# A change to a kernel

A Trainium2 kernel in raw Bass. Each change is traced through the code before it is run; then its result is given, and at the end why.

## The inputs

From the reference program:

~~~python
D_MODEL = 1024
BATCH = 1
SEQ = 256
DEPTH = 2
CHUNK = 64
PLE_DIM = 256
N_A = DEPTH // 2
N_B = DEPTH - N_A
POOL_WINDOWS = (2, 4, 8, 16)
N_POOL_GROUPS = len(POOL_WINDOWS)
POOL_GROUP_DIM = D_MODEL // N_POOL_GROUPS
POOL_WMAX = max(POOL_WINDOWS)
SB_HEADS = 16
SB_HEAD_DIM = D_MODEL // SB_HEADS
SB_SCALE = SB_HEAD_DIM ** -0.5
Q_BLOCK = 128
EPS = 1e-6
MLA_HEADS = 8
MLA_NOPE = 64
MLA_ROPE = 32
MLA_V = 64
MLA_QK = MLA_NOPE + MLA_ROPE
MLA_Q_RANK = 256
MLA_KV_RANK = 128
ROPE_THETA = 10000.0
MOBA_HEADS = 8
MOBA_HEAD_DIM = 64
MOBA_W = MOBA_HEADS * MOBA_HEAD_DIM
MOBA_BLOCK = 256
MOBA_TOPK = 3
MOBA_Q_CHUNK = 16
S5_GROUP = 16
S5_GROUPS = D_MODEL // S5_GROUP
S5_STATE = 64
S5_CHUNK = 128
DT_MIN = 1e-3
DT_MAX = 1e-1
D_FF = 4 * D_MODEL
N_EVEN = (DEPTH + 1) // 2
N_ODD = DEPTH // 2
IN_SIZES = [MLA_Q_RANK, MLA_KV_RANK, MLA_ROPE, MOBA_W, MOBA_W, MOBA_W]
IN_COLS = sum(IN_SIZES)
IN_SPLITS = [int(v) for v in np.cumsum(IN_SIZES)[:-1]]
def setup_inputs(seed=0):
    out = dict(first_inputs(seed))
    for name, value in second_inputs(seed + 1).items():
        if name != "x":
            out[name + "_2"] = value
    return out
def setup_inputs(seed=0):
    import zlib
    import numpy as np
    out = dict(_drawn_inputs(seed))
    spreads = {}
    factors = {'a_norm': 2.715,
     'a_scale': 3.822,
     'kv_norm': 5.144,
     'k_norm': 8.0,
     'b_norm': 5.034,
     'b_q_norm': 8.0,
     'mix_norm_g_2': 6.69,
     'g_cq_2': 8.0,
     'g_ckv_2': 8.0,
     'g_qn_mla_2': 8.0,
     'g_kn_mla_2': 8.0,
     'g_qn_moba_2': 8.0,
     'g_kn_moba_2': 8.0,
     'lam_re_2': 64.0,
     'lam_im_2': 34.816,
     'log_dt_2': 39.88,
     'b_re_2': 46.808,
     'b_im_2': 50.288,
     'c_re_2': 48.664,
     'c_im_2': 51.8,
     'ffn_norm_g_2': 8.0}
    for name, (base, spread) in spreads.items():
        noise = np.random.default_rng([zlib.crc32(name.encode()), seed]).standard_normal(out[name].shape)
        drawn = base * np.exp(spread * noise) if base else spread * noise
        out[name] = __import__('jax').numpy.asarray(drawn.astype(out[name].dtype))
    for name, factor in factors.items():
        out[name] = (out[name] * factor).astype(out[name].dtype)
    return out
~~~

## The kernel

This version passes the check below. Parts that the changes do not touch are left out, as marked.

~~~python
from contextlib import ExitStack
import concourse.bass as bass
from concourse import mybir
F32 = mybir.dt.float32
BF16 = mybir.dt.bfloat16
ALU = mybir.AluOpType
ACT = mybir.ActivationFunctionType
AX_X = mybir.AxisListType.X
P = 128
S, D = 256, 1024
NT = S // P
KC = D // P
EPS = 1e-6
WINDOWS = (2, 4, 8, 16)
RING = 5
# ... lines 16 to 18 left out
MH, MQK, MNOPE, MROPE = 8, 96, 64, 32
G, GI, GP = 64, 16, 64
L = 8
NC = S // L
FB = 8
# ... lines 24 to 38 left out
def constants():
# ... lines 40 to 62 left out
        pool[:, g, 256:384] = m[P:, P:]
# ... lines 64 to 70 stand in the diff
            bank = self.banks[self.turn % len(self.banks)]
            self.turn += 1
        q = len(self.bank)
        assert name not in self.at, name
# ... lines 75 to 85 stand in the diff
            u.add((stage, nb, t), freed_by)
# ... lines 87 to 133 left out
    for kind in ("moba", "mla"):
# ... lines 135 to 167 left out
    u.banks, u.turn = [4, 5, 6, 7], 0
# ... lines 169 to 186 left out
    u.banks, u.turn = list(range(8)), 4
# ... lines 188 to 218 left out
    for name, reader in (("inject", ("inject", 3)), ("taps", ("fir", 3)), ("readout", ("state_out", 3))):
# ... lines 220 to 226 left out
def mlp_loads(w, add, cols, layer):
    w1, w2 = w["w_ff1_2"][layer], w["w_ff2_2"][layer]
    for i in range(FB + 2):
        if i < FB:
            add(("f1", layer, i), [(0, cols(w1, 512 * i, 512 * i + 512))], (("f1", layer, i), 0, 1))
        if layer == 0 and i == 1:
            add("rawB", [(1024 * n, w[b][0].rearrange("g p i -> g (p i)")) for n, b in
                         enumerate(("b_re_2", "b_im_2", "b_re_2"))], ("bcT", 3))
            add("rawC", [(GP * n, w[c][0]) for n, c in enumerate(("c_re_2", "c_im_2", "c_re_2"))], ("bcT", 7))
# ... lines 236 to 248 stand in the diff
    blocks = loads(w)
    slot = {name: n % RING for n, (name, _, _) in enumerate(blocks)}
    landed = {}
    for n, (name, parts, _) in enumerate(blocks):
        before = landed[blocks[n - RING][0]] if n >= RING else 0
        landed[name] = before + 16 * len(parts)
    done = u.done
    with ExitStack() as ctx:
# ... lines 257 to 260 left out
        ps = [ctx.enter_context(nc.psum_tensor(f"bank{i}", [P, 512], F32)) for i in range(8)]
# ... lines 262 to 265 left out
        work = sb("work", [P, 12288])
# ... lines 267 to 291 left out
        gain_gi = sb("gain_gi", [P, G])
        log_dt = sb("log_dt", [G, 2])
        block_landed = [sem(f"block_landed{i}") for i in range(RING)]
# ... lines 295 to 311 left out
        chunked = [sem("chunked_a"), sem("chunked_b")]
# ... lines 313 to 316 left out
        def weights(name, k, n, at=0):
            return ring[:, slot[name], at:at + k * n].rearrange("p (k n) -> p k n", k=k)
        def tok(at, n=D):
# ... lines 320 to 323 left out
        q_tok, k_tok, v_tok, z_tok = (tok(2048 * n) for n in range(4))
# ... lines 325 to 340 left out
        probsT = aux[:, 4352:5504].rearrange("p (b n) -> p b n", b=3)
# ... lines 342 to 344 left out
        taps = aux[:, 5120:6144]
# ... lines 346 to 364 left out
# ... lines 365 to 381 stand in the diff
                    if name == "rawC":
                        dst = ring[0:rows, slot[name], 0:3072].rearrange("p (o r c) -> p r o c", o=GI, r=3)[:, at // GP]
# ... lines 384 to 406 stand in the diff
                    if ready:
                        ready(k)
                    for cc in range(2):
                        c = 2 * k + cc
                        if c < chunks:
                            for t in range(NT):
                                last = pe.transpose(b[0:width, cc * S + t * P:cc * S + t * P + P],
                                                    src[:, t, c * width:(c + 1) * width], ident)
                    last.then_inc(pe_done, 1)
            def product(stage, nb, name, stationary, k_chunks, width=512, turned_by=None, at=0):
                weights_here(name)
                wv = weights(name, k_chunks, width if at is None else width, 0) if at == 0 else at
# ... lines 419 to 425 stand in the diff
                    last.then_inc(pe_done, 1)
# ... lines 427 to 438 stand in the diff
                    for t in range(NT):
# ... lines 440 to 451 stand in the diff
# ... lines 452 to 488 left out
            turn("b", x, ready=x_gated(0))
# ... lines 490 to 501 stand in the diff
# ... lines 502 to 510 left out
                    pe.matmul(b[:, S:S + P], bf[:, 0, :], bf[:, 1, :], start=False, stop=False,
                              skip_group_check=True).then_inc(pe_done, 1)
# ... lines 513 to 519 stand in the diff
                    pe.matmul(b[:, S:S + P], tneg, sps[:, n % 3, S:S + P], start=False, stop=True,
                              skip_group_check=True).then_inc(pe_done, 1)
# ... lines 522 to 553 left out
            for kind in ("moba", "mla"):
# ... lines 555 to 557 left out
# ... lines 558 to 564 stand in the diff
# ... lines 565 to 598 left out
            def mlp(layer, ready):
                turn(("ffn", layer), x, ready=ready)
                acc = [ps[k] for k in range(4)]
                for i in range(FB + 2):
# ... lines 603 to 619 left out
                    if i >= 2:
# ... lines 621 to 623 left out
                        for t in range(NT):
                            for nb in range(2):
# ... lines 626 to 632 left out
                                if n == FB - 1:
                                    last.then_inc(pe_done, 1)
# ... lines 635 to 641 stand in the diff
                        last = pe.transpose(b[:, (q % 8) * G:(q % 8) * G + G],
                                            pw[:, q, :, :].rearrange("p r c -> p (r c)"), ident[0:G, 0:G])
                    last.then_inc(pe_done, 1)
                for k in range(8):
# ... lines 646 to 650 left out
                    for i in range(8):
# ... lines 652 to 654 left out
                        last = pe.transpose(b[:, i * G:(i + 1) * G], v[:, n, GP * swapped:GP * swapped + P],
# ... lines 656 to 670 stand in the diff
                                     readout[:, g, 0:L, :].rearrange("p k o -> p (k o)"),
# ... lines 672 to 683 stand in the diff
                    last = pe.transpose(b[:, g * NC:(g + 1) * NC], xg[:, f].rearrange("p j i -> p (j i)"),
                                        ident[0:NC, 0:NC])
                last.then_inc(pe_done, 1)
# ... lines 687 to 701 left out
            for n in range(4):
# ... lines 703 to 706 left out
                for fl in range(2):
# ... lines 708 to 710 left out
                    for k in range(L):
# ... lines 712 to 718 stand in the diff
# ... lines 719 to 725 left out
                last.then_inc(pe_done, 1)
            for n in range(4):
                b = begin(("state_outT", n))
                emptied(("state_out", 2 * (n // 2) + 1))
# ... lines 730 to 750 stand in the diff
                act.activation(dst, b[:, :] if src is None else src, func, scale=scale).then_inc(act_emptied, 1)
            def turned_out(stage, pairs, units=(1, 3), width=P):
                for k in units:
# ... lines 754 to 763 left out
# ... lines 764 to 773 stand in the diff
                             1.0 if m is None else rstd[:, m, t:t + 1], func)
            act.dma_start(x[:, :, :], w["x"].rearrange("b (t p) n -> p (b t) n", p=P)).then_inc(x_landed, 16)
            act.dma_start(cst[:, :], w["tables"]).then_inc(tables_landed, 16)
            act.dma_start(vrows[:, :], w["vecs"]).then_inc(vecs_landed, 16)
# ... lines 778 to 786 stand in the diff
# ... lines 787 to 798 left out
            def gate(name):
                b = filled(name)
# ... lines 801 to 813 stand in the diff
                tokens_out("k", nb, k_tok, 1)
# ... lines 815 to 822 left out
            for i in range(NH + 3):
# ... lines 824 to 830 stand in the diff
                if 2 <= i < NH + 2:
                    n = i - 2
                    b = filled(("loga", n))
                    act.activation(sticks[:, n % 3, :], b[:, 0:384], ACT.Exp).then_inc(act_emptied, 1)
# ... lines 835 to 838 left out
            for nb in range(2):
# ... lines 840 to 851 stand in the diff
# ... lines 852 to 862 left out
            for n, kind in enumerate(("moba", "mla")):
                moba = kind == "moba"
                tq, tk = turned_qk[kind]
                for which, dst, name in (("q", tq, "qn_" + kind), ("k", tk, "kn_" + kind)):
                    turned_out(which + kind, [(dst, name, True)], units=(1,) if moba else (1, 3),
# ... lines 868 to 876 stand in the diff
                                   accum_out=den[:, n, i, 1:2]).then_inc(act_emptied, 1)
            turned_out("o2", [(hT, None, False)])
            def mlp(layer, m):
# ... lines 880 to 896 stand in the diff
                    if layer == 0 and i == 1:
                        for k in range(3):
                            q = min(8, 20 - 8 * k)
                            copy_out(("powT", k), powT[:, 8 * k:8 * k + q, :].rearrange("p q g -> p (q g)"),
                                     bank(("powT", k))[:, 0:q * G])
# ... lines 902 to 921 stand in the diff
                b = filled(("inject", n))
                act.activation(states[:, 0, 1:NC + 1, 16 * n:16 * n + 16], b[:, :].rearrange("p (g c) -> p c g", g=16),
                               ACT.Copy).then_inc(act_emptied, 1)
            for n in range(4):
                copy_out(("injectx", n), states[:, 1, 1 + 8 * n:9 + 8 * n, :].rearrange("p c g -> p (c g)"))
            for n in range(4):
                b = filled(("state_out", n))
# ... lines 929 to 935 stand in the diff
                for t in range(NT):
                    gate((("gate", hh), 0, t))
# ... lines 938 to 954 stand in the diff
                    for n, (dst, name, one) in enumerate(pairs):
# ... lines 956 to 959 left out
                        for cc in range(min(2, chunks - 2 * k)):
                            c = 2 * k + cc
                            ins = dve.tensor_scalar(dst[0:width, c, :], b[0:width, cc * S:cc * S + S],
# ... lines 963 to 985 stand in the diff
                for t in range(NT):
                    b = filled(("mixed", nb, t))
                    emptied(("za", nb, t))
                    dve.tensor_tensor(h[:, t, nb * 512:(nb + 1) * 512], b[:, :], z_tok[:, t, nb * 512:(nb + 1) * 512],
                                      ALU.mult).then_inc(dve_emptied, 1)
# ... lines 991 to 995 left out
            def gate_in(name, t, nb, other, free):
# ... lines 997 to 1000 left out
# ... lines 1001 to 1007 stand in the diff
                dve.tensor_tensor(xs, xs, s, ALU.add).then_inc(x_updated, 1)
# ... lines 1009 to 1014 left out
            def norm_heads(buf, n, width):
                sq = squares[:, 0:n * width].rearrange("p (n c) -> p n c", n=n)
                k = headnorms[0] = headnorms[0] + 1
# ... lines 1018 to 1024 stand in the diff
            emptied(("k", 1, 1))
# ... lines 1026 to 1030 left out
            emptied(("zb", 1, 1))
# ... lines 1032 to 1038 stand in the diff
                    k = (i - 3) // 4
                    b = filled(("stick_out", k))
                    hv, zv = (a[:, :, 256 * k:256 * k + 256].rearrange("p t (n d) -> p n t d", d=HD) for a in (h, z_tok))
                    dve.tensor_tensor(hv, b[:, :].rearrange("p (n t d) -> p n t d", n=4, t=NT), zv, ALU.mult)\
                        .then_inc(dve_emptied, 1)
# ... lines 1044 to 1087 left out
            for n, kind in enumerate(("moba", "mla")):
# ... lines 1089 to 1093 left out
                for i in range(MH + 3):
# ... lines 1095 to 1102 left out
                    if i >= 3 and (i - 3) % 4 == 3:
# ... lines 1104 to 1107 left out
                        at = (512 if moba else 0) + 256 * k
# ... lines 1109 to 1116 left out
            def s5_powers():
                tau = 2 * np.pi
                c1 = 6.28125
                c2 = float(np.float32(np.round((tau - c1) * 2 ** 20) / 2 ** 20))
# ... lines 1121 to 1128 stand in the diff
                link(dve.tensor_scalar(lam[:, 10, :], lam[:, 4, :], 0.5 * np.pi, None, ALU.add))
                for a, o in ((lam[:, 4, :], lam[:, 6, :]), (lam[:, 10, :], lam[:, 7, :])):
# ... lines 1131 to 1135 left out
                    link(dve.scalar_tensor_tensor(out=o, in0=turns, scalar=-c3, in1=o, op0=ALU.mult, op1=ALU.add))
# ... lines 1137 to 1144 stand in the diff
                dve.tensor_tensor(es, e, sn, ALU.mult)
# ... lines 1146 to 1182 left out
            def s5_inputs():
                sgn = const("sgn")[:, 0:1]
                for k in range(8):
                    b = filled(("bcT", k))
                    dst = (Bs, Bx, Cs, Cx)[k // 2][:, 8 * (k % 2):8 * (k % 2) + 8, :].rearrange("p i g -> p (i g)")
                    if k < 4:
                        dve.tensor_copy(dst, b[:, :]).then_inc(dve_emptied, 1)
# ... lines 1190 to 1196 stand in the diff
                dve.tensor_tensor(m2, Bx, fi, ALU.mult)
                link(dve.tensor_tensor(m3, Bs, fi, ALU.mult))
# ... lines 1199 to 1211 stand in the diff
                bs, bx = (v[:, :, gs].rearrange("p i g -> p g i").unsqueeze(2).broadcast_to([P, 8, L, GI])
                          for v in (Bs, Bx))
                m1, m2 = (v[:, 0:1024].rearrange("p (g j i) -> p g j i", g=8, j=L) for v in (t1, t2))
# ... lines 1215 to 1227 stand in the diff
                                  .broadcast_to([P, L, 8, GI]), ALU.mult).then_inc(dve_emptied, 1)
            def mlp(layer, m):
                turned_out(("ffn", layer), [(hT, f"ffn{layer}", False)])
                means(m)
                for i in range(FB + 2):
# ... lines 1233 to 1239 stand in the diff
# ... lines 1240 to 1247 left out
                for t in range(NT):
                    for nb in range(2):
                        b = filled(("acc", layer, 2 * t + nb))
                        xs = x[:, t, nb * 512:(nb + 1) * 512]
# ... lines 1252 to 1272 stand in the diff
                                  gain_gi[:, 16 * n:16 * n + 16].unsqueeze(2).broadcast_to([P, 16, NC]),
                                  ALU.mult).then_inc(dve_emptied, 1)
# ... lines 1275 to 1277 left out
            for c in range(2, NC):
                before, now = states[:, :, c - 1, :], states[:, :, c, :]
# ... lines 1280 to 1286 left out
            for n in range(4):
# ... lines 1288 to 1292 left out
# ... lines 1293 to 1298 stand in the diff
            for hh in range(2):
                for t in range(NT):
                    gate_in((("gate", hh), 0, t), t, hh, bank((("val", hh), 0, t))[:, :], (("val", hh), 0, t))
# ... lines 1302 to 1340 stand in the diff
                          for v in (Cs, Cx))
# ... lines 1342 to 1355 stand in the diff
# ... lines 1356 to 1390 left out
~~~

## The check

Each version is built for the chip and then run in the instruction-level simulator with its race detector on. The run must end, and the outputs must be finite and agree with the reference within bounds. A version can fail by a data race, a semaphore race, a deadlock, NaN or inf, wrong values, a read of memory that it has not written, or a refusal by the build. The simulator fills memory that was never written with NaN and refuses most reads of bytes that still belong to an earlier tile.

## Change 1, to the kernel above

~~~diff
--- before.py
+++ after.py
@@ -64,7 +64,7 @@
     return c, pool.reshape(P, NPOOL)
 class Units:
     def __init__(self):
-        self.at, self.bank, self.before, self.act, self.dve = {}, [], [], [], []
+        self.at, self.bank, self.before, self.by, self.count = {}, [], [], [], []
         self.last, self.turn, self.banks = {}, 0, list(range(8))
     def add(self, name, freed_by, bank=None):
         if bank is None:
@@ -75,11 +75,13 @@
         self.at[name] = q
         self.bank.append(bank)
         self.before.append(self.last.get(bank))
-        self.act.append((self.act[-1] if q else 0) + ("a" in freed_by))
-        self.dve.append((self.dve[-1] if q else 0) + ("v" in freed_by))
+        self.by.append(freed_by)
+        self.count.append(self.by.count(freed_by))
         self.last[bank] = q
     def done(self, name):
         return self.at[name] + 1
+    def emptied(self, name):
+        return self.count[self.at[name]]
 def gemm(u, stage, blocks, freed_by):
     for nb in range(blocks):
         for t in range(NT):
@@ -236,13 +238,6 @@
         if i >= 2:
             add(("f2", layer, i - 2), [(0, w2[512 * (i - 2):512 * (i - 2) + 512, :].rearrange("(k p) n -> p k n", p=P))],
                 ("f2", (FB - 1) * layer + i - 2) if i - 2 < FB - 1 else ("acc", layer, 3))
-class Reader:
-    def __init__(self, eng):
-        self.eng, self.seen = eng, {}
-    def need(self, semaphore, value):
-        if value > self.seen.get(semaphore.name, 0):
-            self.eng.wait_ge(semaphore, value)
-            self.seen[semaphore.name] = value
 def program(nc, w, out):
     import numpy as np
     u = plan()
@@ -365,17 +360,16 @@
         block = ctx.enter_context(nc.Block())
         @block.sync
         def _(sp):
-            r = Reader(sp)
             stores = {"inject": w_stored, "readout": v_stored, "taps": t_stored}
             for n, (name, parts, _) in enumerate(blocks):
                 if n >= RING:
                     reader = blocks[n - RING][2]
                     if reader[0] == "f2":
-                        r.need(f2_done, reader[1] + 1)
+                        sp.wait_ge(f2_done, reader[1] + 1)
                     else:
-                        r.need(pe_done, done(reader))
+                        sp.wait_ge(pe_done, done(reader))
                 if name[0] in stores:
-                    r.need(stores[name[0]], 16 * 8)
+                    sp.wait_ge(stores[name[0]], 16 * 8)
                 for at, src in parts:
                     rows, cols = src.shape[0], src.shape[1] * (src.shape[2] if len(src.shape) > 2 else 1)
                     dst = ring[0:rows, slot[name], at:at + cols]
@@ -384,23 +378,25 @@
                     elif len(src.shape) > 2:
                         dst = dst.rearrange("p (k n) -> p k n", k=src.shape[1])
                     sp.dma_start(dst, src).then_inc(block_landed[slot[name]], 16)
-            r.need(dve_emptied, u.dve[u.at[("acc", 1, 3)]])
+            sp.wait_ge(dve_emptied, u.emptied(("acc", 1, 3)))
             sp.dma_start(out.rearrange("b (t p) n -> p (b t) n", p=P), x[:, :, :]).then_inc(out_stored, 16)
             sp.wait_ge(out_stored, 16)
         @block.tensor
         def _(pe):
-            r = Reader(pe)
             def begin(name):
                 before = u.before[u.at[name]]
-                if before is not None:
-                    r.need(act_emptied, u.act[before])
-                    r.need(dve_emptied, u.dve[before])
+                if before is not None and u.by[before] == "a":
+                    pe.wait_ge(act_emptied, u.count[before])
+                elif before is not None:
+                    pe.wait_ge(dve_emptied, u.count[before])
                 return bank(name)
             def emptied(name):
-                r.need(act_emptied, u.act[u.at[name]])
-                r.need(dve_emptied, u.dve[u.at[name]])
+                if u.by[u.at[name]] == "a":
+                    pe.wait_ge(act_emptied, u.emptied(name))
+                else:
+                    pe.wait_ge(dve_emptied, u.emptied(name))
             def weights_here(name):
-                r.need(block_landed[slot[name]], landed[name])
+                pe.wait_ge(block_landed[slot[name]], landed[name])
             def turn(stage, src, units=range(4), width=P, chunks=8, ready=None):
                 for k in units:
                     b = begin(("T", stage, k))
@@ -419,7 +415,7 @@
                 for t in range(NT):
                     b = begin((stage, nb, t))
                     for k in range(k_chunks):
-                        if turned_by:
+                        if turned_by and t == 0 and k % 2 == 0:
                             emptied(("T", turned_by, k // 2))
                         last = pe.matmul(b[:, 0:width], stationary[:, k, t * P:(t + 1) * P], wv[:, k, :],
                                          start=(k == 0), stop=(k == k_chunks - 1))
@@ -427,12 +423,12 @@
             def x_has(stage):
                 return lambda k: emptied((stage, k // 2, 1))
             def x_gated(before):
-                return lambda k: r.need(x_updated, before + (2 if k < 2 else 4))
-            r.need(tables_landed, 16)
-            r.need(vecs_landed, 16)
+                return lambda k: pe.wait_ge(x_updated, before + (2 if k < 2 else 4))
+            pe.wait_ge(tables_landed, 16)
+            pe.wait_ge(vecs_landed, 16)
             b = begin("vec")
             pe.transpose(b[:, 0:NVEC], vrows[:, :], ident[0:NVEC, 0:NVEC]).then_inc(pe_done, 1)
-            r.need(p_landed, 32)
+            pe.wait_ge(p_landed, 32)
             for l in range(2):
                 b = begin(("pT", l))
                 for cc in range(2):
@@ -440,12 +436,12 @@
                         last = pe.transpose(b[:, cc * S + t * P:cc * S + t * P + P],
                                             p_tok[:, l, t, cc * P:(cc + 1) * P], ident)
                 last.then_inc(pe_done, 1)
-            r.need(x_landed, 16)
+            pe.wait_ge(x_landed, 16)
             turn("a", x)
             for stage in ("u", "za"):
                 for nb in range(2):
                     product(stage, nb, (stage, nb), hT, KC, turned_by="a")
-            r.need(pools_landed, 16)
+            pe.wait_ge(pools_landed, 16)
             for g in range(4):
                 b = begin(("pool", g))
                 emptied(("u", g // 2, 1))
@@ -490,12 +486,12 @@
             for stage in ("k", "v"):
                 for nb in range(2):
                     product(stage, nb, (stage, nb), hT, KC, turned_by="b")
-            turn("k", k_tok, ready=lambda k: r.need(heads_normed, 1))
+            turn("k", k_tok, ready=lambda k: pe.wait_ge(heads_normed, 1))
             for stage in ("q", "zb"):
                 for nb in range(2):
                     product(stage, nb, (stage, nb), hT2, KC, turned_by="b")
-            turn("q", q_tok, ready=lambda k: r.need(heads_normed, 2))
-            r.need(masks_ready, 4)
+            turn("q", q_tok, ready=lambda k: pe.wait_ge(heads_normed, 2))
+            pe.wait_ge(masks_ready, 4)
             for i in range(NH + 3):
                 if i < NH:
                     b = begin(("logits", i))
@@ -513,7 +509,7 @@
                 if 2 <= i < NH + 2:
                     n = i - 2
                     b = bank(("loga", n))
-                    r.need(sp_ready, n + 1)
+                    pe.wait_ge(sp_ready, n + 1)
                     pe.matmul(b[:, 0:S], tneg, sps[:, n % 3, 0:S], start=False, stop=False, skip_group_check=True)
                     pe.matmul(b[:, P:S], allneg[:, :], sps[:, n % 3, S:S + P], start=False, stop=False,
                               skip_group_check=True)
@@ -558,7 +554,7 @@
                 for which, src, normed in (("q", qb if moba else qm, 3 if moba else 4),
                                            ("k", kb if moba else km, 6 if moba else 5)):
                     turn(which + kind, src, units=range(2 if moba else 4), width=P if moba else MQK,
-                         ready=lambda k: r.need(heads_normed, normed))
+                         ready=lambda k: pe.wait_ge(heads_normed, normed))
                 for i in range(MH + 3):
                     if i < MH:
                         b = begin(("scores", kind, i))
@@ -635,7 +631,7 @@
                         if n < FB - 1:
                             last.then_inc(f2_done, 1)
             def s5_coefficients():
-                r.need(powers_ready, 1)
+                pe.wait_ge(powers_ready, 1)
                 for k in range(3):
                     b = begin(("powT", k))
                     for q in range(8 * k, min(8 * k + 8, 20)):
@@ -656,15 +652,15 @@
                                             ident[0:G, 0:G])
                     last.then_inc(pe_done, 1)
             def s5_chunk(f):
-                r.need(injects_made, f + 1)
+                pe.wait_ge(injects_made, f + 1)
                 for k in range(2):
                     b = begin(("wT", f, k))
                     for g in range(4):
                         last = pe.transpose(b[:, g * P:(g + 1) * P],
                                             inject[:, 4 * k + g, :, :].rearrange("p j i -> p (j i)"), ident)
                     last.then_inc(pe_done, 1)
-                r.need(pads_filled, f + 1)
-                r.need(readouts_made, f + 1)
+                pe.wait_ge(pads_filled, f + 1)
+                pe.wait_ge(readouts_made, f + 1)
                 b = begin(("taps", f))
                 for g in range(8):
                     last = pe.matmul(b[:, 0:P], pads[:, g * P:(g + 1) * P],
@@ -672,12 +668,12 @@
                                      start=(g == 0), stop=(g == 7))
                 last.then_inc(pe_done, 1)
             mlp(0, x_has("w_o"))
-            turn("mix1", h, ready=lambda k: r.need(h_normed, 2))
+            turn("mix1", h, ready=lambda k: pe.wait_ge(h_normed, 2))
             b = begin("gain_gi")
-            r.need(gain_rows_ready, 1)
+            pe.wait_ge(gain_rows_ready, 1)
             pe.transpose(b[:, 0:G], gain_rows[:, 1, :], ident[0:G, 0:G]).then_inc(pe_done, 1)
             for n in range(4):
-                r.need(regrouped_a if n < 2 else regrouped_b, 1)
+                pe.wait_ge(regrouped_a if n < 2 else regrouped_b, 1)
                 b = begin(("ug", n))
                 for g in range(16):
                     f = 16 * n + g
@@ -712,7 +708,7 @@
                         last = pe.matmul(dst[:, :, k:L], wt[:, (f % 4) * 8 + k, :], src[:, :, 0:L - k],
                                          start=(k == 0), stop=(k == L - 1), skip_group_check=True)
                 last.then_inc(pe_done, 1)
-            r.need(states_ready, 1)
+            pe.wait_ge(states_ready, 1)
             for n in range(4):
                 b = begin(("state_out", n))
                 half, part = n // 2, n % 2
@@ -730,21 +726,20 @@
                 for jj in range(4):
                     last = pe.transpose(b[:, jj * P:(jj + 1) * P], yc[:, n // 2, 4 * (n % 2) + jj, :], ident)
                 last.then_inc(pe_done, 1)
-            r.need(gelu_ready, 4)
+            pe.wait_ge(gelu_ready, 4)
             for hh in range(2):
                 for name in ("val", "gate"):
                     product((name, hh), 0, (name, hh), hT2, KC)
             mlp(1, x_gated(8))
         @block.scalar
         def _(act):
-            r = Reader(act)
             steps_done = [0]
             def link(ins):
                 steps_done[0] += 1
                 ins.then_inc(act_step, 1)
                 act.wait_ge(act_step, steps_done[0])
             def filled(name):
-                r.need(pe_done, done(name))
+                act.wait_ge(pe_done, done(name))
                 return bank(name)
             def copy_out(name, dst, src=None, scale=1.0, func=ACT.Copy):
                 b = filled(name)
@@ -764,10 +759,10 @@
                     ins.then_inc(act_emptied, 1)
             def squares_of_x(m):
                 for t in range(NT):
-                    r.need(ssq_ready, 2 * m + t)
+                    act.wait_ge(ssq_ready, 2 * m + t)
                     act.activation(junk[:, :], x[:, t, :], ACT.Square, accum_out=ssq[:, m, t:t + 1]).then_inc(ssq_ready, 1)
             def root(m):
-                r.need(rstd_ready, m + 1)
+                act.wait_ge(rstd_ready, m + 1)
             def tokens_out(stage, nb, dst, m=None, func=ACT.Copy, width=512):
                 for t in range(NT):
                     copy_out((stage, nb, t), dst[:, t, nb * width:(nb + 1) * width], bank((stage, nb, t))[:, 0:width],
@@ -778,9 +773,9 @@
             for l in range(2):
                 act.dma_start(p_tok[:, l], w["p"][l, 0].rearrange("(t p) n -> p t n", p=P)).then_inc(p_landed, 16)
             act.dma_start(aux[:, 2048:2048 + NPOOL], w["pools"]).then_inc(pools_landed, 16)
-            r.need(x_landed, 16)
+            act.wait_ge(x_landed, 16)
             squares_of_x(0)
-            r.need(gains_ready, 3)
+            act.wait_ge(gains_ready, 3)
             for l in range(2):
                 copy_out(("pT", l), pT[:, l, :, :].rearrange("p c s -> p (c s)"))
             turned_out("a", [(hT, "a_norm", False)])
@@ -801,13 +796,13 @@
                 n = sigs[0]
                 sigs[0] += 1
                 if n >= 2:
-                    r.need(x_updated, n - 1)
+                    act.wait_ge(x_updated, n - 1)
                 act.activation(sig[:, n % 2, :], b[:, :], ACT.Sigmoid).then_inc(act_emptied, 1)
             for nb in range(2):
                 for t in range(NT):
                     gate(("gate0", nb, t))
             turned_out("b", [(hT, "kv_norm", False), (hT2, "b_norm", False)])
-            r.need(x_updated, 4)
+            act.wait_ge(x_updated, 4)
             squares_of_x(1)
             root(1)
             for nb in range(2):
@@ -824,7 +819,7 @@
                 if i < NH:
                     b = filled(("logits", i))
                     if i >= 3:
-                        r.need(sp_ready, i - 2)
+                        act.wait_ge(sp_ready, i - 2)
                     link(act.activation(logs[:, i % 3, :], b[:, 0:384], ACT.Abs))
                     link(act.activation(logs[:, i % 3, :], logs[:, i % 3, :], ACT.Exp, scale=-1.0))
                     act.activation(logs[:, i % 3, :], logs[:, i % 3, :], ACT.Ln, bias=1.0).then_inc(logs_ready, 1)
@@ -840,12 +835,12 @@
                 for t in range(NT):
                     gate(("gate1", nb, t))
             turned_out("mix0", [(hT, "mix0", False)])
-            r.need(x_updated, 8)
+            act.wait_ge(x_updated, 8)
             squares_of_x(2)
             root(2)
             tokens_out("wc", 0, cbuf, 2, width=416)
             tokens_out("wq", 0, qb, 2)
-            r.need(lowr_ready, 1)
+            act.wait_ge(lowr_ready, 1)
             for nb in range(2):
                 for t in range(NT):
                     copy_out(("uq", nb, t), qm[:, t, nb * 384:(nb + 1) * 384], bank(("uq", nb, t))[:, 0:384],
@@ -868,9 +863,9 @@
                                width=P if moba else MQK)
                 for i in range(MH):
                     b = filled(("scores", kind, i))
-                    r.need(max_ready, MH * n + i + 1)
+                    act.wait_ge(max_ready, MH * n + i + 1)
                     if i >= 3:
-                        r.need(pe_done, done(("probsT", kind, i - 3)))
+                        act.wait_ge(pe_done, done(("probsT", kind, i - 3)))
                     act.activation(probs[:, i % 3, 0:P], b[:, 0:P], ACT.Exp, bias=nmax[:, n, i, 0:1],
                                    accum_out=den[:, n, i, 0:1])
                     act.activation(probs[:, i % 3, P:384], b[:, P:384], ACT.Exp, bias=nmax[:, n, i, 1:2],
@@ -880,17 +875,17 @@
                 turned_out(("ffn", layer), [(hT, f"ffn{layer}", False)])
                 squares_of_x(m)
                 if layer == 0:
-                    r.need(lam_landed, 48)
+                    act.wait_ge(lam_landed, 48)
                     act.activation(log_dt[:, 1:2], log_dt[:, 0:1], ACT.Exp).then_inc(dt_ready, 1)
-                    r.need(zr_ready, 1)
+                    act.wait_ge(zr_ready, 1)
                     act.activation(lam[:, 5, :], lam[:, 3, :], ACT.Exp).then_inc(exp_ready, 1)
-                    r.need(angle_ready, 1)
+                    act.wait_ge(angle_ready, 1)
                     act.activation(lam[:, 8:10, :], lam[:, 6:8, :], ACT.Sin).then_inc(sin_ready, 1)
                 for i in range(FB + 2):
                     if 1 <= i <= FB:
                         n = i - 1
                         if n >= 2:
-                            r.need(f2_done, (FB - 1) * layer + n - 1)
+                            act.wait_ge(f2_done, (FB - 1) * layer + n - 1)
                         for k in range(2):
                             copy_out(("fT", layer, n, k), hidT[:, n % 2, 2 * k:2 * k + 2, :].rearrange("p c s -> p (c s)"),
                                      func=ACT.Square)
@@ -902,20 +897,20 @@
                     if layer == 0 and i >= 2:
                         f = i - 2
                         if f:
-                            r.need(w_stored, 16 * f)
+                            act.wait_ge(w_stored, 16 * f)
                         for k in range(2):
                             copy_out(("wT", f, k), inject_T[:, 512 * k:512 * k + 512])
             mlp(0, 3)
-            r.need(dve_emptied, u.dve[u.at[("acc", 0, 3)]])
+            act.wait_ge(dve_emptied, u.emptied(("acc", 0, 3)))
             squares_of_x(4)
-            r.need(h_normed, 2)
-            r.need(v_stored, 16 * 8)
+            act.wait_ge(h_normed, 2)
+            act.wait_ge(v_stored, 16 * 8)
             for t in range(NT):
                 for half in range(2):
                     act.dma_start(xc[half][16 * t:16 * t + 16, :, :],
                                   h[:, t, 512 * half:512 * half + 512]).then_inc(chunked[half], 16)
             turned_out("mix1", [(hT, "mix1", False)])
-            r.need(chunked[1], 32)
+            act.wait_ge(chunked[1], 32)
             act.activation(xg[:, 32:64].rearrange("p g j i -> p j g i"),
                            xc[1].rearrange("p j (g i) -> p j g i", i=GI), ACT.Copy).then_inc(regrouped_b, 1)
             for n in range(4):
@@ -929,7 +924,7 @@
                 dst = yc[:, n // 2, :, 64 * (n % 2):64 * (n % 2) + 64].rearrange("p j (g o) -> p j g o", g=4)
                 act.activation(dst, b[:, :].rearrange("p (g j o) -> p j g o", g=4, j=L), ACT.Copy).then_inc(act_emptied, 1)
             for n in range(4):
-                r.need(dve_emptied, u.dve[u.at[("state_outT", 2 * (n // 2) + 1)]])
+                act.wait_ge(dve_emptied, u.emptied(("state_outT", 2 * (n // 2) + 1)))
                 act.activation(hT2[:, 2 * n:2 * n + 2, :], ybuf[:, 2 * n:2 * n + 2, :], ACT.Gelu_apprx_tanh)\
                     .then_inc(gelu_ready, 1)
             for hh in range(2):
@@ -938,17 +933,16 @@
             mlp(1, 5)
         @block.vector
         def _(dve):
-            r = Reader(dve)
             steps_done = [0]
             def link(ins):
                 steps_done[0] += 1
                 ins.then_inc(dve_step, 1)
                 dve.wait_ge(dve_step, steps_done[0])
             def filled(name):
-                r.need(pe_done, done(name))
+                dve.wait_ge(pe_done, done(name))
                 return bank(name)
             def emptied(name):
-                r.need(act_emptied, u.act[u.at[name]])
+                dve.wait_ge(act_emptied, u.emptied(name))
             def turned_out(stage, pairs, units=(0, 2), width=P, chunks=8):
                 for k in units:
                     b = filled(("T", stage, k))
@@ -963,23 +957,23 @@
                                                     gain(name, 0 if one else c, width), None, ALU.mult)
                     ins.then_inc(dve_emptied, 1)
             def means(m):
-                r.need(ssq_ready, 2 * m + 2)
+                dve.wait_ge(ssq_ready, 2 * m + 2)
                 dve.tensor_scalar(ms[:, m, :], ssq[:, m, :], 1.0 / D, EPS, ALU.mult, ALU.add).then_inc(ms_ready, 1)
             def add_to_x(stage, nb_at, nb, t):
                 b = filled((stage, nb, t))
                 xs = x[:, t, nb_at * 512:(nb_at + 1) * 512]
                 dve.tensor_tensor(xs, xs, b[:, :], ALU.add).then_inc(dve_emptied, 1)
             dve.memset(allneg[:, :], -1.0).then_inc(masks_ready, 1)
-            r.need(tables_landed, 16)
+            dve.wait_ge(tables_landed, 16)
             dve.tensor_copy(bf[:, 0, :], ident).then_inc(masks_ready, 1)
             dve.tensor_copy(bf[:, 1, :], const("mask_st")).then_inc(masks_ready, 1)
             dve.tensor_copy(bf[:, 2, :], const("mask_ts")).then_inc(masks_ready, 1)
             b = filled("vec")
             dve.tensor_copy(vcols[:, :], b[:, 0:NVEC]).then_inc(dve_emptied, 1)
-            r.need(dve_emptied, 1)
+            dve.wait_ge(dve_emptied, 1)
             for name, scale in (("q_norm", HD ** -0.5), ("qn_moba", HD ** -0.5), ("qn_mla", MQK ** -0.5)):
                 dve.tensor_scalar(gain(name), gain(name), scale, None, ALU.mult).then_inc(gains_ready, 1)
-            r.need(gains_ready, 3)
+            dve.wait_ge(gains_ready, 3)
             means(0)
             turned_out("a", [(hT, "a_norm", False)])
             for nb in range(2):
@@ -1001,7 +995,7 @@
                 ins = dve.tensor_tensor(s, s, other, ALU.mult)
                 if free:
                     ins.then_inc(dve_emptied, 1)
-                    r.need(dve_emptied, u.dve[u.at[free]])
+                    dve.wait_ge(dve_emptied, u.emptied(free))
                 else:
                     link(ins)
                 xs = x[:, t, nb * 512:(nb + 1) * 512]
@@ -1018,7 +1012,7 @@
                 link(dve.tensor_tensor(sq, buf, buf, ALU.mult))
                 link(dve.tensor_reduce(ssh[:, 0:n], sq, AX_X, ALU.add))
                 dve.tensor_scalar(msh[:, 0:n], ssh[:, 0:n], 1.0 / width, EPS, ALU.mult, ALU.add).then_inc(headms_ready, 1)
-                r.need(headr_ready, k)
+                dve.wait_ge(headr_ready, k)
                 dve.tensor_tensor(buf, buf, rsh[:, 0:n].unsqueeze(2).broadcast_to([P, n, width]), ALU.mult)\
                     .then_inc(heads_normed, 1)
             headnorms = [0]
@@ -1032,7 +1026,7 @@
             for i in range(NH + 3):
                 if i < NH:
                     b = bank(("logits", i))
-                    r.need(logs_ready, i + 1)
+                    dve.wait_ge(logs_ready, i + 1)
                     dve.scalar_tensor_tensor(out=sps[:, i % 3, :], in0=b[:, 0:384], scalar=0.0, in1=logs[:, i % 3, :],
                                              op0=ALU.max, op1=ALU.add).then_inc(sp_ready, 1)
                 if i >= 3 and (i - 3) % 4 == 3:
@@ -1121,8 +1115,8 @@
                 c3 = float(np.float32(tau - c1 - c2))
                 magic = 12582912.0
                 lr, li = lam[:, 0, :], lam[:, 1, :]
-                r.need(dt_ready, 1)
-                r.need(lam_landed, 48)
+                dve.wait_ge(dt_ready, 1)
+                dve.wait_ge(lam_landed, 48)
                 dt = log_dt[:, 1:2]
                 dve.tensor_scalar(lam[:, 3, :], lr, dt, None, ALU.mult).then_inc(zr_ready, 1)
                 link(dve.tensor_scalar(lam[:, 4, :], li, dt, 0.5, ALU.mult, ALU.mult))
@@ -1137,8 +1131,8 @@
                     ins = dve.tensor_scalar(o, o, 3.1415925, -3.1415925, ALU.min, ALU.max)
                     link(ins)
                 dve.tensor_copy(lam[:, 12, :], lam[:, 4, :]).then_inc(angle_ready, 1)
-                r.need(sin_ready, 1)
-                r.need(exp_ready, 1)
+                dve.wait_ge(sin_ready, 1)
+                dve.wait_ge(exp_ready, 1)
                 e, sn, co = lam[:, 5, :], lam[:, 8, :], lam[:, 9, :]
                 s2, es, es2, e1, cosv = (lam[:, n, :] for n in (12, 13, 14, 15, 16))
                 link(dve.tensor_tensor(s2, sn, sn, ALU.mult))
@@ -1190,7 +1184,7 @@
                     else:
                         dve.tensor_scalar(dst, b[:, :], sgn, None, ALU.mult).then_inc(dve_emptied, 1)
                 emptied(("powT", 2))
-                r.need(dve_emptied, u.dve[u.at[("bcT", 7)]])
+                dve.wait_ge(dve_emptied, u.emptied(("bcT", 7)))
                 fr, fi = (powT[:, q, :].unsqueeze(1).broadcast_to([P, GI, G]) for q in (18, 19))
                 m1, m2, m3 = (v[:, 0:1024].rearrange("p (i g) -> p i g", i=GI) for v in (t1, t2, work[:, 0:1024]))
                 dve.tensor_tensor(m1, Bs, fr, ALU.mult)
@@ -1199,13 +1193,13 @@
                 link(dve.tensor_tensor(Bs, m1, m2, ALU.add))
                 link(dve.tensor_tensor(m1, Bx, fr, ALU.mult))
                 dve.tensor_tensor(Bx, m1, m3, ALU.subtract).then_inc(inputs_scaled, 1)
-                r.need(inputs_scaled, 1)
+                dve.wait_ge(inputs_scaled, 1)
                 dve.tensor_copy(a8[:, 0, :], powT[:, 8, :])
                 dve.tensor_copy(a8[:, 1, :], powT[:, 17, :])
                 dve.tensor_scalar(a8[:, 2, :], powT[:, 17, :], -1.0, None, ALU.mult)
             def s5_inject(f):
                 if f:
-                    r.need(pe_done, done(("taps", f - 1)))
+                    dve.wait_ge(pe_done, done(("taps", f - 1)))
                 gs = slice(8 * f, 8 * f + 8)
                 ar, ai = (powT[:, q:q + 8, gs][:, ::-1, :].rearrange("p q g -> p g q").unsqueeze(3)
                           .broadcast_to([P, 8, L, GI]) for q in (0, 9))
@@ -1215,13 +1209,13 @@
                 dve.tensor_tensor(m1, ar, bs, ALU.mult)
                 link(dve.tensor_tensor(m2, ai, bx, ALU.mult))
                 dve.tensor_tensor(inject, m1, m2, ALU.add).then_inc(injects_made, 1)
-                r.need(pads_zeroed, 1)
+                dve.wait_ge(pads_zeroed, 1)
                 diagonal = work[:, 9856:9856 + 8 * 144].rearrange("p (g n) -> p g n", n=144)[:, :, 0:GI]
                 dve.tensor_copy(diagonal, Bs[:, :, gs].rearrange("p i g -> p g i")).then_inc(pads_filled, 1)
             def s5_taps(f):
                 b = filled(("taps", f))
                 if f:
-                    r.need(t_stored, 16 * f)
+                    dve.wait_ge(t_stored, 16 * f)
                 dve.tensor_tensor(taps.rearrange("p (k g o) -> p k g o", k=L, g=8),
                                   b[:, 0:P].rearrange("p (k o) -> p k o", k=L).unsqueeze(2).broadcast_to([P, L, 8, GI]),
                                   const("bmask").rearrange("p (g o) -> p g o", g=8).unsqueeze(1)
@@ -1233,7 +1227,7 @@
                     if i < FB:
                         for t in range(NT):
                             b = filled((("f1", layer, i), 0, t))
-                            r.need(rstd_ready, m + 1)
+                            dve.wait_ge(rstd_ready, m + 1)
                             dve.tensor_scalar(hid[:, i % 2, t, :], b[:, :], rstd[:, m, t:t + 1], 0.0, ALU.mult, ALU.max)\
                                 .then_inc(dve_emptied, 1)
                     if layer == 0:
@@ -1252,21 +1246,21 @@
                         dve.tensor_tensor(xs, xs, b[:, :], ALU.add).then_inc(dve_emptied, 1)
             mlp(0, 3)
             means(4)
-            r.need(gain_landed, 16)
+            dve.wait_ge(gain_landed, 16)
             dve.tensor_copy(gain_rows[:, 1, :].rearrange("p (j i) -> p j i", j=L),
                             gain_rows[:, 0, 0:GI].unsqueeze(1).broadcast_to([G, L, GI])).then_inc(gain_rows_ready, 1)
-            r.need(rstd_ready, 5)
+            dve.wait_ge(rstd_ready, 5)
             for t in range(NT):
                 dve.tensor_scalar(h[:, t, :], x[:, t, :], rstd[:, 4, t:t + 1], None, ALU.mult).then_inc(h_normed, 1)
             turned_out("mix1", [(hT, "mix1", False)])
-            r.need(chunked[0], 32)
+            dve.wait_ge(chunked[0], 32)
             dve.tensor_copy(xg[:, 0:32].rearrange("p g j i -> p j g i"),
                             xc[0].rearrange("p j (g i) -> p j g i", i=GI)).then_inc(regrouped_a, 1)
             b = filled("gain_gi")
             dve.tensor_copy(gain_gi[:, :], b[:, 0:G]).then_inc(dve_emptied, 1)
-            r.need(dve_emptied, u.dve[u.at["gain_gi"]])
-            r.need(w_stored, 16 * 8)
-            r.need(t_stored, 16 * 8)
+            dve.wait_ge(dve_emptied, u.emptied("gain_gi"))
+            dve.wait_ge(w_stored, 16 * 8)
+            dve.wait_ge(t_stored, 16 * 8)
             for n in range(4):
                 b = filled(("ug", n))
                 dve.tensor_tensor(ug[:, 16 * n:16 * n + 16, :], b[:, :].rearrange("p (g c) -> p g c", g=16),
@@ -1293,6 +1287,7 @@
                 ins.then_inc(dve_emptied, 1)
             for n in range(4):
                 b = filled(("state_outT", n))
+                dve.wait_ge(dve_emptied, u.emptied(("fir", 2 * (n // 2) + 1)))
                 yv = ybuf[:, 4 * (n // 2):4 * (n // 2) + 4, :].rearrange("p c s -> p (c s)")\
                     .rearrange("p (n j) -> p n j", j=L)[:, :, 4 * (n % 2):4 * (n % 2) + 4]
                 dve.tensor_tensor(yv, yv, b[:, :].rearrange("p (j n) -> p n j", j=4), ALU.add).then_inc(dve_emptied, 1)
@@ -1302,39 +1297,38 @@
             mlp(1, 5)
         @block.gpsimd
         def _(pool):
-            r = Reader(pool)
             pool.memset(half_neg[:, :], -0.5).then_inc(halves_ready, 1)
             pool.dma_start(gain_rows[:, 0, 0:GI], w["mix_norm_g_2"][1].rearrange("(g i) -> g i", i=GI))\
                 .then_inc(gain_landed, 16)
-            r.need(halves_ready, 1)
+            pool.wait_ge(halves_ready, 1)
             def root(m):
-                r.need(ms_ready, m + 1)
+                pool.wait_ge(ms_ready, m + 1)
                 pool.tensor_tensor(rstd[:, m, :], ms[:, m, :], half_neg[:, 0:NT], ALU.pow).then_inc(rstd_ready, 1)
             def head_root(k, n):
-                r.need(headms_ready, k)
+                pool.wait_ge(headms_ready, k)
                 pool.tensor_tensor(rsh[:, 0:n], msh[:, 0:n], half_neg[:, 0:n], ALU.pow).then_inc(headr_ready, 1)
             root(0)
             root(1)
             head_root(1, NT * NH)
             head_root(2, NT * NH)
             root(2)
-            r.need(lowms_ready, 2)
+            pool.wait_ge(lowms_ready, 2)
             pool.tensor_tensor(lowr[:, :], lowms[:, :], half_neg[:, 0:4], ALU.pow).then_inc(lowr_ready, 1)
             for k in range(3, 7):
                 head_root(k, NT * MH)
             root(3)
-            r.need(pe_done, done(("soft_out", "mla", 1)))
+            pool.wait_ge(pe_done, done(("soft_out", "mla", 1)))
             pool.dma_start(lam[:, 0, :], w["lam_re_2"][0]).then_inc(lam_landed, 16)
             pool.dma_start(lam[:, 1, :], w["lam_im_2"][0]).then_inc(lam_landed, 16)
             pool.dma_start(log_dt[:, 0:1], w["log_dt_2"][0].rearrange("(g a) -> g a", a=1)).then_inc(lam_landed, 16)
             pool.memset(pads, 0.0).then_inc(pads_zeroed, 1)
-            r.need(inputs_scaled, 1)
+            pool.wait_ge(inputs_scaled, 1)
             stored = 0
             for f in range(8):
                 gs = slice(8 * f, 8 * f + 8)
                 if f:
-                    r.need(pe_done, done(("taps", f - 1)))
-                    r.need(v_stored, 16 * f)
+                    pool.wait_ge(pe_done, done(("taps", f - 1)))
+                    pool.wait_ge(v_stored, 16 * f)
                 ar, ai = (powT[:, q:q + 9, gs].rearrange("p q g -> p g q").unsqueeze(3)
                           .broadcast_to([P, 8, L + 1, GI]) for q in (0, 9))
                 cs, cx = (v[:, :, gs].rearrange("p i g -> p g i").unsqueeze(2).broadcast_to([P, 8, L + 1, GI])
@@ -1342,14 +1336,14 @@
                 tmp = t3.rearrange("p (g k o) -> p g k o", g=8, k=L + 1)
                 pool.tensor_tensor(readout, ar, cs, ALU.mult).then_inc(pool_step, 1)
                 pool.tensor_tensor(tmp, ai, cx, ALU.mult).then_inc(pool_step, 1)
-                r.need(pool_step, 2 * f + 2)
+                pool.wait_ge(pool_step, 2 * f + 2)
                 pool.tensor_tensor(readout, readout, tmp, ALU.add).then_inc(readouts_made, 1)
-                r.need(readouts_made, f + 1)
+                pool.wait_ge(readouts_made, f + 1)
                 pool.dma_start(w["scratch_readout"][:, 1024 * f:1024 * f + 1024].rearrange("p (g n) -> p g n", g=8),
                                readout[:, :, 1:L + 1, :].rearrange("p g k o -> p g (k o)")).then_inc(v_stored, 16)
-                r.need(act_emptied, u.act[u.at[("wT", f, 1)]])
+                pool.wait_ge(act_emptied, u.emptied(("wT", f, 1)))
                 pool.dma_start(w["scratch_inject"][:, 1024 * f:1024 * f + 1024], inject_T).then_inc(w_stored, 16)
-                r.need(dve_emptied, u.dve[u.at[("taps", f)]])
+                pool.wait_ge(dve_emptied, u.emptied(("taps", f)))
                 pool.dma_start(w["scratch_taps"][:, 1024 * f:1024 * f + 1024], taps).then_inc(t_stored, 16)
             root(4)
             root(5)
~~~

### Trace

1. Hunks in order.
- `Units`: lists `act`/`dve` become `by`/`count`, and a method `emptied(name)` is added.
- `Reader` goes. Each `r.need` becomes a plain `wait_ge` on SP, PE, ACT, DVE and Pool.
- SP: ring reuse waits on `f2_done`, `pe_done` and the stores. The output wait uses `u.emptied(("acc", 1, 3))`.
- PE `begin`/`emptied`: one wait, on `act_emptied` or `dve_emptied`, instead of both.
- PE `product`: the `T` wait runs only for `t == 0` and even k.
- PE remainder: DMA, `heads_normed`, `sp_ready`, s5 and gelu waits rewritten.
- ACT: `filled`, `squares_of_x`, `root`, the gate, logits, scores, MLP and chunk waits rewritten.
- DVE: `emptied` waits on `act_emptied` with `u.emptied(name)`. One wait on `("fir", 2 * (n // 2) + 1)` is added before the `ybuf` add.
- Pool: root, readout and scratch-store waits rewritten.

2. Count arithmetic. Old: `act[q]` was the number of units up to q containing "a". New: `count[q]` is `by.count(freed_by)` after the append, so q is included. For units "v","a","a","v" the old lists are act 0,1,2,2 and dve 1,1,1,2; the new count is 1,1,2,2, equal to the owner's figure each time. A unit marked with both letters would break this. The printed readers that increment do so on one engine only: `vec` DVE, `pT` ACT, `T` units 0 and 2 DVE and 1 and 3 ACT, `acc` DVE, `wT` ACT, `taps` DVE, `ug` DVE, `inject` ACT. The `plan` lines are left out.

3. `vec` check: DVE waits `dve_emptied` 1 after its first increment, as before. In `plan` order `vec` is the first DVE unit, which this literal fits.

4. Could removing `Reader` turn a skipped wait into a stuck one? It skipped values at or below one already seen by the same engine. None of the printed semaphores is cleared or decremented, so a repeated lower wait is met at once. Value 0 was also skipped. Now `act.wait_ge(ssq_ready, 2 * m + t)` runs with 0 for m=0, t=0, and 0 >= 0 holds. Next is 1 after the first increment. For m=1 it waits 2 then 3, and the last, m=5, waits 10 then 11. Each is produced by the preceding ACT activation. No stall.

5. `product`. For t=0, k=0,2,4,6 PE waits T units 0,1,2,3; k=1 reads chunk 1 of unit 0, already awaited. For t=1 all four have been awaited by the same in-order engine. The next `nb` repeats the waits. All eight chunks are covered, by both DVE (0,2) and ACT (1,3).

6. Bank reuse with one wait. Does a non-freeing engine still read a bank when PE overwrites it? `logits`: DVE reads it for `sps` and ACT for `Abs`. PE writes `loga` into its bank after `sp_ready >= n + 1`; DVE had waited `logs_ready`, which follows ACT's `Abs` through links. Then ACT's `Exp` increments `act_emptied`. For i=0, 3 and 15 the chain is the same. `scores`: ACT waits `max_ready` before `Exp`, so DVE's reading precedes the ACT increment. `val`: DVE reads it as `other` and increments `dve_emptied`. These close on data edges, with no need for the second count.

7. Now the lost second wait in `emptied`. The old PE wait on `("state_out", 1)` also required all earlier DVE units, `fir` among them. DVE wrote `ybuf` for `fir`, then reads it for `state_outT`. The Trainium skill's Vector engine page says that the DRAIN does not make a same-engine read-after-write safe, so a semaphore is needed. The new line `dve.wait_ge(dve_emptied, u.emptied(("fir", 2 * (n // 2) + 1)))` supplies it: n=0,1 wait for fir 1, n=2,3 for fir 3. Those increments come earlier in DVE order (`ins.then_inc(dve_emptied, 1)` in the loop before), so no deadlock. `state_outT` n and n+1 write disjoint j ranges, 0..3 and 4..7.

8. Other DVE chains that used PE. Residual x: `x_has("w_o")` waits DVE units `(w_o, k // 2, 1)`, so layer 0's `acc` add through `filled` follows the earlier add. The later gate update of x follows `dve.wait_ge(dve_emptied, u.emptied("gain_gi"))`, which lies after `acc` in DVE's count. Layer 1 has `x_gated(8)`, values 10 and 12, for which `x_updated` is incremented by the x write itself. Ordered.

9. ACT reading x. `squares_of_x(3)` comes after `turned_out(("ffn", 0))`; unit 3 was turned by PE after `(w_o, 1, 1)` was emptied by DVE, and ACT waits `pe_done` for it. Both column halves are covered. `squares_of_x(4)` waits `acc` 3 explicitly. `squares_of_x(5)` follows the turn gated at 12.

10. DVE `emptied` pairs `act_emptied` with the named unit's own count. That would be wrong for a DVE-freed name. Printed names are `za`, `k`, `zb`, `powT`: `tokens_out("k", ...)` and `copy_out(("powT", k), ...)` show ACT freeing for two, and `za`/`zb` are consumed from `z_tok` after this ACT wait. Some calls in left-out lines cannot be read.

11. Cross-engine uses with explicit counts: ACT on `state_outT` and `acc` against `dve_emptied`, both incremented by DVE; Pool on `wT` against `act_emptied` and `taps` against `dve_emptied`; SP on `acc`. Types match. For f=0 `s5_chunk` can finish without any store; for f=7 Pool waits the unit's own count, reached by that copy.

12. Turned q and k are made half by ACT and half by DVE. A PE wait that named only the last T unit would formerly have covered both. The PE waits ahead of `logits` and `scores` stand in left-out lines, so this is undecided on the page. The printed `product` names each unit. The same goes for the head of the `fir` loop.

13. MLP: `hid[:, i % 2]` is rewritten at i after `filled` of f1 block i, which PE issues after the transposes of block i-2 (done at trip i-1). `hidT` on ACT waits `f2_done` n-1 for n>=2: n=2 waits 1, n=7 waits 6, layer 1 adds 7. The value equals the old one.

14. `s5`: `s5_inputs` waits ACT's `powT` 2 and its own `bcT` 7; `s5_inject(f)` waits `taps` f-1. Pool's readout waits `v_stored` 16f and `pool_step` 2f+2. Nothing weakened.

15. Weighing. No operand, shape or bank changes. The riskiest new ordering is the `ybuf` read-modify-write, closed by the new `fir` wait. What remains is a possible one-engine wait in left-out PE lines where both engines wrote the operand; that would be a data race. No printed line shows it, so a pass is expected.

Verdict before the run: it passes the check (chance of passing: 77 in 100).

### Result

The version passed the check.

## Why change 1 passed

A near version failed with a data race:

~~~text
RaceCondition: Single-core race (core 0)
READ(work) without proper synchronization with prior op WRITE(work) which is DVE instruction #493, but this READ is only synchronized with DVE instructions through #492.
Prior Instruction I-5155 : DVE TensorScalarPtr wait:S[pe_done]>=299 out=[dt.float32@work_set+10752:[[12288, 128], [1, 256]]] in=[dt.float32@hT_set+512:[[2048, 128], [1, 256]], dt.float32@vcols_set+66:[[81, 128], [1, 1]], dt.float32@bank6_set:[[512, 128], [1, 256]]] op0=AluOpType.mult reverse0=False op1=AluOpType.add reverse1=False apply_transpose=False is_tensor_scalar_addr=False is_scalar_tensor_tensor=True is_tensor_tensor_scan=False negate_second_output=False 
[cut]
~~~

From that version to this one:

~~~diff
--- before.py
+++ after.py
@@ -1288,4 +1288,5 @@
             for n in range(4):
                 b = filled(("state_outT", n))
+                dve.wait_ge(dve_emptied, u.emptied(("fir", 2 * (n // 2) + 1)))
                 yv = ybuf[:, 4 * (n // 2):4 * (n // 2) + 4, :].rearrange("p c s -> p (c s)")\
                     .rearrange("p (n j) -> p n j", j=L)[:, :, 4 * (n % 2):4 * (n % 2) + 4]
~~~

The easiest place to break is `ybuf`. DVE writes it when it empties the `fir` banks, then reads it back in `dve.tensor_tensor(yv, yv, b[:, :]..., ALU.add)`. Before the change PE's `emptied(("state_out", 2 * (n // 2) + 1))` waited on both counters, so `pe_done` for `state_outT` could also carry the DVE `fir` writes. The new `emptied` waits only on `act_emptied`, because `state_out` is emptied by ACT, and that edge is gone.

The near version differs only in lacking `dve.wait_ge(dve_emptied, u.emptied(("fir", 2 * (n // 2) + 1)))`. Its message names a DVE write to `work` at 10752 that multiplies `hT_set+512` by a `vcols` column and adds `bank6`, with the reader ordered only through #492, not #493. That is likely a write of `fir` 1 (chunk 2, if `ybuf` starts at 10240) against the first `state_outT` add; the reader is not named.

The added wait covers `fir` 1 for n = 0, 1 and `fir` 3 for n = 2, 3. Both increments precede it in DVE order, so it cannot hang. The deciding rule is the message's, and the Trainium skill's Vector engine page agrees: queue order and DRAIN do not make a same-engine read-after-write safe. The remaining dropped waits are covered by data edges or were never needed, as the pass indicates for the simulator.

On a chip. No chip run of this version is shown, and a pass in the simulator leaves that open.

The trace in hindsight. Step 7 decided it: it found the lost second wait, the `ybuf` read-after-write and the new line, with the right units for each n. Step 7's claim that the old wait covered `fir` rests on the unseen order in `plan`; the near version's message supports it. Step 6 on `scores` and step 13 on the f1 and transpose order also lean on left-out lines. The pass settles, for the simulator, step 12's doubt about operands turned by both engines, step 10's unread `emptied` calls and step 2's doubt about a unit marked with both letters.

To carry over. When a wait on two engines' counters is narrowed to the one that empties the named unit, list the later accesses that the dropped counter ordered, directly or through a third engine, and find another wait for each (or, between accesses of one engine, an explicit drain).
